# A change to a kernel

A Trainium2 kernel in raw Bass. Each change is traced through the code before it is run; then its result is given, and at the end why.

## The inputs

From the reference program:

~~~python
D_MODEL = 1024
BATCH = 1
SEQ = 1024
DEPTH = 1
N_MIXERS = 2
EPS = 1e-6
ATT_Q_HEADS = 16
ATT_KV_HEADS = 4
ATT_GROUP = ATT_Q_HEADS // ATT_KV_HEADS
ATT_HEAD_DIM = 64
WINDOW = 128
ATT_BLOCK = 128
REL_BUCKETS = 32
REL_MAX_DIST = 128
RET_HEADS = 4
RET_QK_DIM = D_MODEL // RET_HEADS
RET_V_DIM = 2 * RET_QK_DIM
RET_CHUNK = 128
ROPE_BASE = 10000.0
FFN_HIDDEN = -(-8 * D_MODEL // (3 * 256)) * 256
CHUNK = 64
N_MOD = 6
M_HEADS = 4
M_QK_DIM = 128
M_V_DIM = 256
M_QK_WIDTH = M_HEADS * M_QK_DIM
M_V_WIDTH = M_HEADS * M_V_DIM
CONV_WIDTH = 4
A_HEADS = 8
Q_LORA = 384
KV_LORA = 256
QK_NOPE = 128
QK_ROPE = 64
V_HEAD = 128
A_V_WIDTH = A_HEADS * V_HEAD
ROPE_THETA = 10000.0
Q_BLOCK = 128
N_BRANCHES = 2
IN_SIZES = (M_QK_WIDTH, M_QK_WIDTH, M_V_WIDTH, M_V_WIDTH, M_HEADS, M_HEADS,
            Q_LORA, KV_LORA, QK_ROPE, N_BRANCHES * D_MODEL)
D_IN = sum(IN_SIZES)
IN_SPLIT_POINTS = tuple(sum(IN_SIZES[:i + 1]) for i in range(len(IN_SIZES) - 1))
N_GROUPS = 4
def setup_inputs(seed=0):
    out = dict(first_inputs(seed))
    for name, value in second_inputs(seed + 1).items():
        if name != "x":
            out[name + "_2"] = value
    return out
def setup_inputs(seed=0):
    import zlib
    import numpy as np
    out = dict(_drawn_inputs(seed))
    spreads = {}
    factors = {'att_sink': 64.0,
     'mix_norm_pre': 3.931,
     'mix_norm_post': 2.864,
     'ffn_norm_pre': 2.675,
     'ffn_norm_post': 3.423,
     'mod_b_2': 3.458,
     'norm1_g_2': 8.0,
     'conv_b_2': 8.0,
     'igate_b_2': 64.0,
     'fgate_b_2': 7.545,
     'q_norm_g_2': 8.0,
     'kv_norm_g_2': 8.0,
     'w_uq_2': 3.751,
     'norm2_g_2': 5.39,
     'b_group_2': 7.762,
     'b_router_2': 8.0,
     'final_norm_g_2': 7.517}
    for name, (base, spread) in spreads.items():
        noise = np.random.default_rng([zlib.crc32(name.encode()), seed]).standard_normal(out[name].shape)
        drawn = base * np.exp(spread * noise) if base else spread * noise
        out[name] = __import__('jax').numpy.asarray(drawn.astype(out[name].dtype))
    for name, factor in factors.items():
        out[name] = (out[name] * factor).astype(out[name].dtype)
    return out
~~~

## The kernel

This version passes the check below. Parts that the changes do not touch are left out, as marked.

~~~python
from contextlib import ExitStack
import numpy as np
import concourse.bass as bass
from concourse import mybir
F32 = mybir.dt.float32
F32R = mybir.dt.float32r
I32 = mybir.dt.int32
U32 = mybir.dt.uint32
ACT = mybir.ActivationFunctionType
ALU = mybir.AluOpType
AX = mybir.AxisListType
P = 128
D = 1024
KD = D // P
S = 1024
NB = S // P
HALF = 512
EPS = 1e-6
FFN = 2816
KF = FFN // P
KIB = 1024
BASE = 16512
X_AT = BASE
A_AT = X_AT + 32 * KIB
B_AT = A_AT + 64 * KIB
W_AT = B_AT + 64 * KIB
C_AT = W_AT + 24 * KIB
FREE_AT = C_AT + 4 * KIB
# ... lines 29 to 33 left out
        self.psum = ctx.enter_context(nc.psum_tensor("psum", [P, 8, HALF], F32))
        at = C_AT
        self.ones = self.place("ones", [P, P], F32, at)
        self.ident = self.place("ident", [P, P], F32, at + 512)
        self.mod = self.place("mod", [P, 96], F32, at + 1024)
        self.gains = self.place("gains", [P, 8, KD], F32, at + 1408)
        self.act_c = self.place("act_c", [P, 2 * KD], F32, at + 1664)
        self.mod_bias = self.place("mod_bias", [P, 96], F32, at + 1792)
        self.eps = self.place("eps", [P, 1], F32, at + 2176)
        self.x = self.place("x_res", [P, KD, S], F32, X_AT)
    def place(self, name, shape, dt, at):
        return self.nc.alloc_sbuf_tensor_at(name, shape, dt, offset=at)
    def sem(self, name):
        s = self.nc.alloc_semaphore(name=name)
        self.sems.append(s)
        return s
# ... lines 50 to 53 left out
    def weights(self, name, kw, raw_at=None):
        at = W_AT if raw_at else W_AT + 8 * kw
        raw = self.place(name + "_w_raw", [P, 2, kw], F32, raw_at or W_AT)
# ... lines 57 to 61 left out
    def __init__(self, chip, name, w_dram, cond_at, mod_at, places, cols=384):
        self.chip, self.w_dram, self.cond_at, self.mod_at, self.COLS = chip, w_dram, cond_at, mod_at, cols
        self.w = (chip.place(name + "_w0", [P, self.SPLIT, self.COLS], F32, places[0]),
                  chip.place(name + "_w1", [P, KD - self.SPLIT, self.COLS], F32, places[1]))
        self.acc = chip.place(name + "_acc", [P, self.COLS], F32, FREE_AT)
        self.w_in, self.summed, self.turned = (chip.sem(f"{name}_{x}") for x in ("w_in", "summed", "turned"))
    def on_sp(self, sp, t):
        sp.wait_ge(self.summed, KD * t + KD)
        cut = self.SPLIT * self.COLS
        for w, part in zip(self.w, (slice(0, cut), slice(cut, KD * self.COLS))):
            sp.dma_start(w[:].rearrange("p k n -> p (k n)"),
                         self.w_dram[ds(t), :, part].rearrange("s p n -> p (s n)")).then_inc(self.w_in, 16)
# ... lines 74 to 98 left out
        at = self.mod_at
# ... lines 100 to 102 left out
    root, done = (chip.sem(f"{name}_{s}") for s in ("root", "done"))
    sums = chip.psum[:, bank:bank + n // HALF, :].rearrange("p h t -> p (h t)")
    def on_dve(dve):
        dve.wait_ge(root, 1)
        nc.vector.reciprocal(out[:], out[:]).then_inc(done, 1)
        dve.wait_ge(done, 1)
    def on_act(act):
        act.wait_ge(summed, 1)
        nc.scalar.activation(out[:], sums, ACT.Sqrt, scale=1.0 / width, bias=chip.eps[:, 0:1]).then_inc(root, 1)
    return on_dve, on_act
def norm_modulate(chip, name, xs, n_k, n, load_x=None, update=None, gain=None, scale_col=None, shift_col=None,
                  hi=None, lo=None, store_x=None, whole=None, beside=None):
# ... lines 115 to 123 left out
    x_in = [chip.sem(f"{name}_x_in{u}") for u in range(4)]
# ... lines 125 to 254 left out
def gemm(chip, name, w_dram, n_m, n_k, hi, lo, n, banks_read, on_act=None, on_dve=None, on_pool=None,
         on_sp=None, on_pe=None, start=None, end=None, chunks=1, raw_at=None, halves=None):
# ... lines 257 to 384 left out
def project(chip, name, w_dram, n_k, hi, lo, n, y, acc, post_gain, gate_col, chunks=1, raw_at=None, load_x=None, beside=None, halves=None):
    nc = chip.nc
    sq = [chip.place(f"{name}_sq{u}", [P, n], F32, FREE_AT + (5 + 4 * u) * KIB) for u in range(2)]
    coef = chip.place(name + "_coef", [P, KD], F32, FREE_AT + 13 * KIB + 256)
    squared, added, copied, coef_made = (chip.sem(f"{name}_{x}") for x in ("squared", "added", "copied", "coef_made"))
    x_in = chip.sem(name + "_x_in")
    def start_sp(sp):
        if load_x is not None:
            sp.dma_start(chip.x[:], load_x).then_inc(x_in, 16)
# ... lines 394 to 407 left out
    def on_act(act, j, u, sums, used, done):
        act.wait_ge(used, done)
        act.wait_ge(added, 2 * j + u + 1)
        nc.scalar.activation(sq[u][:], sums, ACT.Square).then_inc(squared, 1)
        if gate_col is None:
            nc.scalar.copy(tile_of(y, 2 * j + u), sums).then_inc(copied, 1)
        else:
            nc.scalar.activation(tile_of(y, 2 * j + u), sums, ACT.Identity, scale=coef[:, ds(2 * j + u)]).then_inc(copied, 1)
# ... lines 416 to 422 left out
    def on_dve(dve, j, u, sums, used, done):
        if beside:
            beside.on_dve(nc.vector, 2 * j + u)
        dve.wait_ge(squared, 2 * j + u + 3)
        dve.wait_ge(added, 2 * j + u + 2)
        nc.vector.tensor_tensor(acc[:], acc[:], sq[u][:], ALU.add).then_inc(added, 1)
# ... lines 429 to 446 left out
        silu_made, gated_made, hi_made, lo_made = (chip.sem(f"{nm}_{s}") for s in ("silu", "gated_", "g_hi_made", "g_lo_made"))
        def start_act(act):
            act.sem_inc(silu_made, 1)
        def on_act(act, j, u, sums, used, done):
            if u == 0:
                act.wait_ge(used, done)
                act.wait_ge(gated_made, j + 1)
                nc.scalar.activation(silu[:], sums, ACT.Silu).then_inc(silu_made, 1)
# ... lines 455 to 479 left out
def token_major(chip, pe, a_hi, a_lo, w_hi, w_lo, n_k, width, before, summed, bank=0):
# ... lines 481 to 489 left out
class BandWeights:
    KW = KD * P
    def __init__(self, chip, w_dram):
        self.nc, self.w_dram = chip.nc, w_dram
        self.raw = chip.place("ba_raw", [P, 2, self.KW], F32, B_AT + 24 * KIB)
        self.hi = chip.place("ba_w_hi", [P, 3, self.KW], F32R, W_AT)
        self.lo = chip.place("ba_w_lo", [P, 3, self.KW], F32R, W_AT + 12 * KIB)
        self.w_in = [chip.sem(f"ba_w_in{u}") for u in range(2)]
        self.hi_made, self.lo_made = chip.sem("ba_hi_made"), chip.sem("ba_lo_made")
# ... lines 499 to 509 left out
def opening(chip, A, h_hi, h_lo, v, bias, bias_table_dram, weights):
# ... lines 511 to 513 left out
    SH, SC = 0, KD
# ... lines 515 to 530 left out
    turned = chip.place("bias_turned", [P, AH, BAND], F32, B_AT + 32 * KIB)
# ... lines 532 to 535 left out
    x_in, sc_in, sh_in = ([chip.sem(f"op_{n}_in{u}") for u in range(4)] for n in ("x", "sc", "sh"))
# ... lines 537 to 707 left out
            v_.tensor_copy(bias[:], turned[:, :, ::-1]).then_inc(q["bias"], 1)
def band_attention(chip, weights, sink_dram, h_hi, h_lo, bias, v, y):
# ... lines 710 to 726 left out
    MX, NM, RS, RD = range(4)
# ... lines 728 to 737 left out
        def _(sp):
            sp.dma_start(sinks[:], sink_dram.broadcast_to([P, AH])).then_inc(sink_in, 16)
            with sp.Fori(1, AG) as g:
                for m in range(3):
                    weights.load(sp, g, m)
# ... lines 743 to 888 left out
    def __init__(self, chip, name, y, hi, lo, n_k, slot=0):
        self.nc, self.y, self.hi, self.lo, self.n_k, self.slot = chip.nc, y, hi, lo, n_k, slot
        self.hi_made, self.lo_made = chip.sem(name + "_hi_made"), chip.sem(name + "_lo_made")
    def on_act(self, act):
        for k in range(self.n_k):
            self.nc.scalar.copy(self.hi[:, k, :], self.y[:, k, :]).then_inc(self.hi_made, 1)
    def on_dve(self, dve):
        for k in range(self.n_k):
            dve.wait_ge(self.hi_made, k + 1)
            self.nc.vector.tensor_tensor(self.lo[:, k, :], self.y[:, k, :], self.hi[:, k, :].bitcast(F32),
                                         ALU.subtract).then_inc(self.lo_made, 1)
# ... lines 900 to 907 left out
    copied = chip.sem("lat_copied")
    def on_act(act, j, u, sums, used, done):
        act.wait_ge(used, done)
        nc.scalar.copy(tile_of(lat, 2 * j + u), sums).then_inc(copied, 1)
# ... lines 912 to 916 left out
    turned = chip.place("rk_turned", [P, S], F32, W_AT + 12 * KIB)
    loaded, made, folded = chip.sem("rk_loaded"), chip.sem("rk_made"), chip.sem("rk_folded")
    def on_sp(sp):
        sp.dma_start(table[:], rope_dram).then_inc(loaded, 16)
        sp.dma_start(fold[:], fold_dram).then_inc(loaded, 16)
    def on_dve(dve):
        dve.wait_ge(loaded, 32)
        nc.vector.tensor_tensor(turned[:], lat1, table[:], ALU.mult).then_inc(made, 1)
        dve.wait_ge(folded, 1)
        nc.vector.tensor_copy(key[:], chip.psum[:, 4:6, :].rearrange("p h t -> p (h t)"))
# ... lines 927 to 932 left out
def latent_attention(chip, w_dram, cq, ckv, table, key, y):
    nc = chip.nc
    WQ, WR, WK, WV, WN = 0, Q_K * P, 2 * Q_K * P, (2 * Q_K + KV_K) * P, (2 * Q_K + 2 * KV_K) * P
    raw = chip.place("la_raw", [P, WN], F32, W_AT)
# ... lines 937 to 950 left out
    MX, NM, RS, RD = range(4)
# ... lines 952 to 956 left out
    def two(b):
        return chip.psum[:, b:b + 2, :].rearrange("p h t -> p (h t)")
    with nc.Block() as block:
        @block.sync
        def _(sp):
            with sp.Fori(0, MH) as h:
                sp.wait_ge(lo_made, h + 1)
                sp.dma_start(raw[:], w_dram[ds(h), :, :].rearrange("h p n -> p (h n)")).then_inc(w_in, 16)
        @block.gpsimd
        def _(pool):
            pool.sem_inc(lo_made, 1)
            with pool.Fori(0, MH) as h:
                pool.wait_ge(hi_made, h + 1)
                nc.gpsimd.tensor_tensor(w_lo[:], raw[:], w_hi[:].bitcast(F32), ALU.subtract).then_inc(lo_made, 1)
# ... lines 971 to 1097 left out
XH, XV, TAPS = 4, 2, 4
def gate_rows(chip, gates, bias_dram, rows_dram, g_cols):
    nc = chip.nc
    r = chip.place("gr_rows", [XH, 7, S], F32, B_AT)
    bias = chip.place("gr_bias", [XH, 2], F32, FREE_AT)
    ONE, LI, F, T, B, G, M = range(7)
    g_blocks = chip.place("gr_blocks", [XH * NB, P], F32, FREE_AT + KIB)
    loaded, step, stored, g_in, g_turned = (chip.sem("gr_" + s) for s in ("loaded", "step", "stored", "g_in", "g_turned"))
    with nc.Block() as block:
        @block.sync
        def _(sp):
            sp.dma_start(bias[:], bias_dram).then_inc(loaded, 16)
            sp.wait_ge(step, 14)
            for i, row in enumerate((M, T, G)):
                sp.dma_start(rows_dram[i, :, :], r[:, row, :]).then_inc(stored, 16)
            sp.wait_ge(stored, 48)
            sp.dma_start(g_blocks[:], rows_dram[2, :, :].rearrange("h (n p) -> (h n) p", p=P)).then_inc(g_in, 16)
        @block.tensor
        def _(pe):
            pe.wait_ge(g_in, 16)
            nc.tensor.transpose(chip.psum[:, 0, 0:XH * NB], g_blocks[:], chip.ident[0:XH * NB, 0:XH * NB]).then_inc(g_turned, 1)
# ... lines 1119 to 1150 left out
def mlstm(chip, w_dram, wv_dram, conv_dram, rows_dram, g_cols, h_hi, h_lo, y):
    nc = chip.nc
    KW, VW, NT = KD * P, XV * P, 4
# ... lines 1154 to 1156 left out
    raw = chip.place("ml_raw", [P, 2, KW], F32, X_AT + 4 * KIB)
# ... lines 1158 to 1188 left out
    def two(b):
        return chip.psum[:, b:b + 2, :].rearrange("p h t -> p (h t)")
# ... lines 1191 to 1394 left out
def merge(chip, name, w_dram, h, branch, out, part_dram, last, halves):
    nc = chip.nc
    th = chip.place(name + "_th", [P, S], F32, FREE_AT)
    mix = chip.place(name + "_mix", [P, 2, S], F32, FREE_AT + 4 * KIB)
    part = chip.place(name + "_part", [P, S], F32, FREE_AT + 12 * KIB)
    th_made, mixed, part_in, stored, added = (chip.sem(f"{name}_{x}") for x in ("th_made", "mixed", "part_in", "stored", "added"))
# ... lines 1401 to 1412 left out
    def on_dve(dve, j, u, sums, used, done):
# ... lines 1414 to 1431 left out
    def start_sp(sp):
        if not last:
            sp.sem_inc(stored, 16)
# ... lines 1435 to 1440 left out
def gated_output(chip, w_dram, hi, lo, gate_col, load_x, halves):
# ... lines 1442 to 1444 left out
    sq = [chip.place(f"go_sq{u}", [P, S], F32, FREE_AT + (8 + 4 * u) * KIB) for u in range(2)]
    halved, added, squared, summed = (chip.sem("go_" + x) for x in ("halved", "added", "squared", "summed"))
    x_in = [chip.sem(f"go_x_in{u}") for u in range(2)]
    def start_sp(sp):
        for u in range(2):
            sp.sem_inc(x_in[u], 16)
    def on_sp(sp, j, u):
        m = 2 * j + u
        sp.wait_ge(halves.lo_made, m + 1)
        sp.wait_ge(x_in[u], 16 * j + 16)
        sp.dma_start(tile_of(chip.x, m), load_x[:, ds(m), :].rearrange("p m t -> p (m t)")).then_inc(x_in[u], 16)
    def start_act(act):
        act.sem_inc(summed, 1)
    def on_act(act, j, u, sums, used, done):
        act.wait_ge(added, 2 * j + u + 3)
        act.wait_ge(summed, 2 * j + u + 1)
        nc.scalar.activation(sq[u][:], tile_of(chip.x, 2 * j + u), ACT.Square).then_inc(squared, 1)
# ... lines 1462 to 1467 left out
    def on_dve(dve, j, u, sums, used, done):
# ... lines 1469 to 1473 left out
        dve.wait_ge(summed, 2 * j + u + 1)
        nc.vector.tensor_tensor(acc[:], acc[:], sq[1 - u][:], ALU.add).then_inc(summed, 1)
    gemm(chip, "go", w_dram, KD, KD, hi, lo, S, lambda pe, j, u: pe.wait_ge(added, 2 * j + u + 1),
         on_act=on_act, on_dve=on_dve, on_sp=on_sp, start={"act": start_act, "dve": start_dve, "sp": start_sp}, halves=halves)
    return acc, sq[1]
G, EPG, TOPK, DE = 4, 8, 2, 256
NE = G * EPG
N_MORE = (TOPK * S - NE) // P
# ... lines 1482 to 1489 stand in the diff
    rstd = chip.place("n3_rstd", [P, S], F32, W_AT + 12 * KIB)
    wr = chip.place("ro_wr", [P, KD, N_OUT], F32, W_AT)
    br = chip.place("ro_br", [N_OUT, 1], F32, W_AT + 2 * KIB)
    coef = chip.place("n3_coef", [P, KD], F32, W_AT + 2 * KIB + 64)
    at = W_AT + 3 * KIB
    s8 = chip.place("ro_s8", [P, 16, NB], F32, at)
    g4 = chip.place("ro_g4", [P, 3, NB, G], F32, at + KIB)
    e8 = chip.place("ro_e8", [P, 5, NB, EPG], F32, at + 2 * KIB)
# ... lines 1498 to 1504 stand in the diff
    both = chip.place("ro_both", [P, TOPK, NB, NE], F32, FREE_AT + 9 * KIB)
    blk = chip.place("ro_blk", [P, N_MORE, NE], F32, FREE_AT + 11 * KIB)
# ... lines 1507 to 1510 left out
    at = FREE_AT + 16 * KIB
    iota = chip.place("ro_iota", [P, P], F32, at)
    upper = chip.place("ro_upper", [P, P], F32, at + 512)
    tok = chip.place("ro_tok", [P, TOPK, NB], F32, at + KIB)
    row = chip.place("ro_row", [P, 1], F32, at + KIB + 64)
# ... lines 1516 to 1526 stand in the diff
    def two(b):
        return chip.psum[:, b:b + 2, :].rearrange("p h t -> p (h t)")
# ... lines 1529 to 1532 left out
    with nc.Block() as block:
        @block.sync
        def _(sp):
            sp.dma_start(wr[:].rearrange("p k n -> p (k n)"), wr_dram).then_inc(q["small_in"], 16)
            sp.dma_start(br[:], br_dram).then_inc(q["small_in"], 16)
# ... lines 1538 to 1552 stand in the diff
                nc.gpsimd.iota(tok[:, c, :], pattern=[[TOPK * P, NB]], base=c - TOPK * S, channel_multiplier=TOPK,
# ... lines 1554 to 1561 left out
            pool.wait_ge(q["bits"], 7)
# ... lines 1563 to 1569 stand in the diff
                if t >= 2:
                    pe.wait_ge(q["copied"], t - 1)
# ... lines 1572 to 1575 left out
                mm.then_inc(q["turned"], 1)
            for n in range(2):
# ... lines 1578 to 1586 stand in the diff
                    mm = nc.tensor.matmul(chip.psum[0:N_OUT, 2 + n, :], wr[:, k, :], half(h[:, k, :], n),
# ... lines 1588 to 1593 left out
            mm.then_inc(q["logits"], 1)
# ... lines 1595 to 1614 left out
        def _(act):
            def copy(t):
                act.wait_ge(q["turned"], t + 1)
                i = t - NB
                if i >= 2:
                    act.wait_ge(t_stored[i % 2], 16 * (i // 2))
                nc.scalar.copy(x_tm[:, t, :] if t < NB else tm[:, i % 2, :], two(4 + 2 * (t % 2))).then_inc(q["copied"], 1)
            def whole(n):
                for k in range(KD):
                    act.wait_ge(q["t"], KD * n + k + 1)
                    nc.scalar.activation(half(h[:, k, :], n), tt[k % 4][:], ACT.Identity, scale=coef[:, k:k + 1],
                                         bias=chip.mod[:, shift_col + k:shift_col + k + 1]).then_inc(q["whole"], 1)
            nc.scalar.activation(warm[:], chip.ones[:, 0:1], ACT.Sqrt)
            for n in range(2):
                act.wait_ge(q["summed"], n + 1)
                nc.scalar.activation(half(rstd, n), chip.psum[:, n, :], ACT.Sqrt, scale=1.0 / D, bias=chip.eps[:, 0:1])\
# ... lines 1631 to 1636 stand in the diff
                copy(t)
            whole(1)
            act.wait_ge(q["small_in"], 32)
            for n in range(2):
                act.wait_ge(q["product"], n + 1)
                nc.scalar.activation(half(lgt, n), chip.psum[0:N_OUT, 2 + n, :], ACT.Identity, bias=br[:, 0:1]).then_inc(q["lgt"], 1)
# ... lines 1643 to 1645 left out
            nc.scalar.activation(g4[:, 1, :, :], g4[:, 0, :, :], ACT.Exp).then_inc(q["exps"], 1)
            nc.scalar.activation(s8[:, 7, :], s8[:, 6, :], ACT.Exp).then_inc(q["exps"], 1)
        @block.vector
        def _(dve):
            n_links = [0]
            def link(instruction):
                n_links[0] += 1
                instruction.then_inc(q["link"], 1)
# ... lines 1654 to 1659 stand in the diff
                dve.wait_ge(q["rstd"], n + 1)
                for k in range(KD):
                    if KD * n + k >= 4:
                        dve.wait_ge(q["whole"], KD * n + k - 3)
# ... lines 1664 to 1690 left out
            v.tensor_tensor(m, o32[:, 0, :, :], o32[:, 1, :, :], ALU.add).then_inc(q["m_made"], 1)
# ... lines 1692 to 1697 left out
            v.tensor_tensor(o32[:, 3, :, :], csum[:].rearrange("p e t -> p t e"), m, ALU.subtract).then_inc(q["before"], 1)
# ... lines 1699 to 1701 left out
            dve.sem_inc(q["exps"], 1)
# ... lines 1703 to 1722 left out
            link(v.tensor_reduce(slot[:], both[:].rearrange("p c t e -> p (c t) e"), axis=AX.X, op=ALU.add))
            link(v.tensor_copy(slot_i[:, 0, :], slot[:]))
# ... lines 1725 to 1731 stand in the diff
                link(v.tensor_tensor(of_blk[:, js, :], iota[:, 0:N_BLK].rearrange("p (o n) -> p o n", o=1).broadcast_to(wide),
# ... lines 1733 to 1735 left out
                v.tensor_tensor(of_blk[:, js, :], of_blk[:, js, :], col(tok[:, c, :]).broadcast_to(wide),
                                ALU.mult).then_inc(q["hot"], 1)
# ... lines 1738 to 1741 left out
            v.tensor_copy(more_rows[:], blk_e[:, 1, :])
# ... lines 1743 to 1755 stand in the diff
        order.append(more)
        more += 1
        for _ in range(2):
# ... lines 1759 to 1762 left out
class ExpertWeights:
    CH, GC, DC = 1024, 4, 2
    def __init__(self, chip, gu_dram, d_dram):
# ... lines 1766 to 1768 left out
        self.d_raw = [chip.place(f"ex_d_raw{u}", [P, self.DC * self.CH], F32, at)
                      for u, at in enumerate((A_AT + 48 * KIB, B_AT + 48 * KIB, B_AT + 16 * KIB))]
# ... lines 1771 to 1777 stand in the diff
            engine.wait_ge(more, 16 * (e - NE + 1))
        else:
            engine.wait_ge(own[i % 3], 16 * sum(k % 3 == i % 3 and self.order[k] < NE for k in range(i + 1)))
# ... lines 1781 to 1784 left out
    def load_more_g(self, pool, i, rows):
        pool.indirect_dma_start(out=self.g_raw[i % 3][:], out_offset=None, in_=self.gu_dram[:, :],
                                in_offset=bass.IndirectOffsetOnAxis(ap=rows, axis=0),
                                bounds_check=NE * P - 1, oob_is_err=False).then_inc(self.more_g_in, 16)
    def load_more_d(self, pool, i, rows):
# ... lines 1790 to 1796 stand in the diff
    LAST = N_BLK - 1
# ... lines 1798 to 1804 left out
    sil = chip.place("ex_silu", [P, DE], F32, FREE_AT + 8 * KIB)
    a_tm = chip.place("ex_a", [P, DE], F32, FREE_AT + 9 * KIB)
# ... lines 1807 to 1815 stand in the diff
    def flat(t, i):
# ... lines 1817 to 1826 left out
            engine.wait_ge(q["d_lo_made"], DC * (i - 2))
# ... lines 1828 to 1833 stand in the diff
                    raw.load_g(sp, i, order[i])
# ... lines 1835 to 1856 stand in the diff
                if i + 3 <= LAST and order[i + 3] >= NE:
# ... lines 1858 to 1865 left out
                    store(i - 1)
# ... lines 1867 to 1872 stand in the diff
                pe.wait_ge(x_in[i % 3], 16 * (i // 3 + 1))
# ... lines 1874 to 1878 left out
                mm.then_inc(q["x_turned"], 1)
# ... lines 1880 to 1894 left out
            def down(i):
# ... lines 1896 to 1899 left out
                for n in range(DC):
# ... lines 1901 to 1905 left out
                    mm.then_inc(q["d_used"], 1)
            def turn_a(i):
                pe.wait_ge(q["a_made"], i + 1)
                for n in range(DC):
# ... lines 1910 to 1915 stand in the diff
                if i >= 1:
# ... lines 1917 to 1922 left out
        def _(act):
# ... lines 1924 to 1972 left out
                    copy_out(i - 1)
# ... lines 1974 to 1979 stand in the diff
                dve.wait_ge(q["g_hi_made"], GC * i + n + 1)
# ... lines 1981 to 1989 left out
            def split_a(i):
                dve.wait_ge(q["a_hi_made"], i + 1)
                nc.vector.tensor_tensor(a_lo[:, i % 2, :], psum_a(i), a_hi[:, i % 2, :].bitcast(F32),
                                        ALU.subtract).then_inc(q["a_lo_made"], 1)
            def gated(i):
# ... lines 1995 to 2004 stand in the diff
                    split_a(i - 1)
# ... lines 2006 to 2013 left out
                    split_g(i + 1, 3)
# ... lines 2015 to 2107 stand in the diff
        low = 32 * KIB
        bias_rows = nc.dram_tensor("bias_rows", [AH, HALF], F32).ap()
        x_mid = nc.dram_tensor("x_mid", [P, KD, S], F32).ap()
# ... lines 2111 to 2117 stand in the diff
        h = pair("h1", A_AT)
        bias = chip.place("bias", [P, AH, BAND], F32, X_AT)
# ... lines 2120 to 2161 left out
        squares = gated_output(chip, A["w_out"], merged_s[0], merged_s[1], 64, x_mid,
                     halves=Halves(chip, "me_s", merged, merged_s[0], merged_s[1], KD))
# ... lines 2164 to 2180 stand in the diff
        return w.reshape(chunks, n_k, P, n_m, P).transpose(3, 0, 2, 1, 4).reshape(n_m * chunks, P, n_k * P)
# ... lines 2182 to 2224 left out
    gains = [columns(I[k][0]) for k in ("mix_norm_pre", "mix_norm_post", "ffn_norm_pre", "ffn_norm_post",
# ... lines 2226 to 2246 left out
        "w_route": row_tiles(np.concatenate([I["w_group_2"][0], I["w_router_2"][0]], 1)),
# ... lines 2248 to 2265 left out
~~~

## The check

Each version is built for the chip and then run in the instruction-level simulator with its race detector on. The run must end, and the outputs must be finite and agree with the reference within bounds. A version can fail by a data race, a semaphore race, a deadlock, NaN or inf, wrong values, a read of memory that it has not written, or a refusal by the build. The simulator fills memory that was never written with NaN and refuses most reads of bytes that still belong to an earlier tile.

## Change 1, to the kernel above

~~~diff
--- before.py
+++ after.py
@@ -1482,8 +1482,8 @@
 N_BLK = NE + N_MORE
 N_OUT = G + NE
 FAR = 1000.0
-def norm_route(chip, gain, scale_col, shift_col, wr_dram, br_dram, h, h_tm_dram, x_tm, weights, more_rows, place_ids, token_ids,
-               xg, raw, squares):
+def norm_route(chip, gain, scale_col, shift_col, wr_dram, br_dram, h, h_tm_dram, x_tm, slot_w, more_rows, token_ids,
+               xg, raw, squares, sums_dram, gate_col, gate_r, weights, in_blk, of_blk):
     nc = chip.nc
     x = chip.x
     tt = [chip.place(f"n3_t{u}", [P, HALF], F32, B_AT + (56 + 2 * u) * KIB) for u in range(4)]
@@ -1498,7 +1498,7 @@
     prod = chip.place("ro_prod", [P, NB, G, EPG], F32, at + 4 * KIB)
     lgt = chip.place("ro_logits_t", [N_OUT, S], F32, W_AT + 8 * KIB)
     o32 = chip.place("ro_o32", [P, 6, NB, NE], F32, FREE_AT)
-    c32 = chip.place("ro_c32", [P, 5, NE], F32, FREE_AT + 6 * KIB)
+    c32 = chip.place("ro_c32", [P, 5, NE], F32, FREE_AT + 14 * KIB)
     n32 = chip.place("ro_n32", [P, 2, NE], I32, FREE_AT + 6 * KIB + 640)
     keep = chip.place("ro_keep", [P, NE, NB], F32, FREE_AT + 7 * KIB)
     csum = chip.place("ro_csum", [P, NE, NB], F32, FREE_AT + 8 * KIB)
@@ -1516,11 +1516,13 @@
     own = chip.place("ro_own", [P, NE], F32, at + KIB + 128)
     beyond = chip.place("ro_beyond", [P, NE], F32, at + KIB + 256)
     warm = chip.place("ro_warm", [P, 1], F32, at + KIB + 384)
-    in_blk = chip.place("ro_in_blk", [P, TOPK * NB, P], F32, X_AT)
-    of_blk = chip.place("ro_of_blk", [P, TOPK * NB, N_BLK], F32, X_AT + 8 * KIB)
+    place_ids = chip.place("ro_place", [P, N_BLK], I32, at + KIB + 480)
+    zero = chip.place("ro_zero", [P, D // 4], F32, at + 2 * KIB)
+    diag = xg[2][:].rearrange("p (k t) -> p k t", k=KD)
     tm = chip.place("ro_tm", [P, 2, D], F32, X_AT + 16 * KIB)
     names = ("small_in", "bits", "coef", "summed", "root", "rstd", "t", "whole", "product", "lgt",
-             "logits", "turned", "copied", "exps", "link", "m_made", "before", "ranked", "hot", "placed")
+             "logits", "turned", "copied", "exps", "link", "m_made", "before", "ranked", "hot", "placed",
+             "zero_made", "zeroed", "cleared", "ids", "diag_made", "spread", "gate_made")
     q = {n: chip.sem("ro_" + n) for n in names}
     t_stored = [chip.sem(f"ro_t_stored{u}") for u in range(2)]
     GL, EL = slice(0, G), slice(G, N_OUT)
@@ -1538,15 +1540,19 @@
             for i in range(2):
                 raw.load_g(sp, i, i)
                 raw.load_d(sp, i, i)
+            sp.wait_ge(q["zero_made"], 1)
+            for c in range(4):
+                sp.dma_start(sums_dram[:, c * (D // 4):(c + 1) * (D // 4)].rearrange("(i p) d -> p i d", p=P),
+                             zero[:].rearrange("p (o d) -> p o d", o=1).broadcast_to([P, NB, D // 4])).then_inc(q["zeroed"], 16)
             for i in range(NB):
                 sp.wait_ge(q["copied"], NB + i + 1)
                 sp.dma_start(h_tm_dram[i * P:(i + 1) * P, :], tm[:, i % 2, :]).then_inc(t_stored[i % 2], 16)
             raw.load_g(sp, 2, 2)
             raw.load_d(sp, 2, 2)
-            for u in range(2):
-                sp.wait_ge(t_stored[u], 16 * NB // 2)
+            sp.wait_ge(q["zeroed"], 64)
         @block.gpsimd
         def _(pool):
+            nc.gpsimd.memset(zero[:], 0.0).then_inc(q["zero_made"], 1)
             nc.gpsimd.iota(iota[:], pattern=[[1, P]], base=0, channel_multiplier=0,
                            allow_small_or_imprecise_dtypes=True).then_inc(q["bits"], 1)
             for c in range(TOPK):
@@ -1563,7 +1569,15 @@
             nc.gpsimd.affine_select(out=upper[:], in_=upper[:], compare_op=ALU.is_gt, fill=0.0, base=0,
                                     pattern=[[1, P]], channel_multiplier=-1).then_inc(q["bits"], 1)
             for u in range(3):
-                nc.gpsimd.memset(xg[u][:], 0.0)
+                if u == 2:
+                    pool.wait_ge(q["spread"], 1)
+                nc.gpsimd.memset(xg[u][:], 0.0).then_inc(q["cleared"], 1)
+            pool.wait_ge(q["cleared"], 3)
+            pool.wait_ge(q["ids"], 2)
+            for u in range(2):
+                pool.wait_ge(t_stored[u], 16 * NB // 2)
+            for i in range(3):
+                raw.gather(nc.gpsimd, i, xg, h_tm_dram, token_ids)
         @block.tensor
         def _(pe):
             def turn(t):
@@ -1578,9 +1592,15 @@
                 nc.tensor.matmul(chip.psum[:, n, :], chip.ones[:], half(squares[0], n), start=True, stop=False)
                 nc.tensor.matmul(chip.psum[:, n, :], chip.ones[:], half(squares[1], n), start=False, stop=True)\
                     .then_inc(q["summed"], 1)
+            pe.wait_ge(q["diag_made"], 1)
+            for n in range(2):
+                mm = nc.tensor.matmul(chip.psum[:, 2 + n, :], chip.ones[:], diag[:, 4 * n:4 * n + 4, :].rearrange("p k t -> p (k t)"),
+                                      start=True, stop=True)
+            mm.then_inc(q["spread"], 1)
             for t in range(4):
                 turn(t)
             pe.wait_ge(q["small_in"], 32)
+            pe.wait_ge(q["gate_made"], 1)
             for n in range(2):
                 for k in range(KD):
                     pe.wait_ge(q["whole"], KD * n + k + 1)
@@ -1631,6 +1651,8 @@
                     .then_inc(q["root"], 1)
             for t in range(2):
                 copy(t)
+            act.wait_ge(q["spread"], 1)
+            nc.scalar.copy(gate_r[:], two(2)).then_inc(q["gate_made"], 1)
             act.wait_ge(q["coef"], 1)
             whole(0)
             for t in range(2, 4):
@@ -1654,6 +1676,9 @@
                 dve.wait_ge(q["link"], n_links[0])
             v = nc.vector
             v.scalar_tensor_tensor(coef[:], chip.mod[:, scale_col:scale_col + KD], 1.0, gain, ALU.add, ALU.mult).then_inc(q["coef"], 1)
+            v.tensor_tensor(diag, chip.ident[:].rearrange("p (o t) -> p o t", o=1).broadcast_to([P, KD, P]),
+                            chip.mod[:, gate_col:gate_col + KD].rearrange("p (k o) -> p k o", o=1).broadcast_to([P, KD, P]),
+                            ALU.mult).then_inc(q["diag_made"], 1)
             for n in range(2):
                 dve.wait_ge(q["root"], n + 1)
                 v.reciprocal(half(rstd, n), half(rstd, n)).then_inc(q["rstd"], 1)
@@ -1725,7 +1750,6 @@
             link(v.tensor_scalar(slot_i[:, 1, :], slot_i[:, 0, :], 7, None, ALU.logical_shift_right))
             link(v.tensor_scalar(slot_i[:, 2, :], slot_i[:, 0, :], P - 1, None, ALU.bitwise_and))
             link(v.tensor_copy(slot_f[:], slot_i[:, 1:3, :]))
-            dve.wait_ge(q["turned"], NB)
             for c in range(TOPK):
                 js = slice(c * NB, (c + 1) * NB)
                 wide = [P, NB, N_BLK]
@@ -1743,13 +1767,13 @@
             dve.wait_ge(q["exps"], 3)
             link(v.tensor_reduce(s8[:, 3, :], g4[:, 1, :, :], axis=AX.X, op=ALU.add))
             link(v.scalar_tensor_tensor(s8[:, 4, :], s8[:, 7, :], 1.0, s8[:, 3, :], ALU.add, ALU.mult))
-            link(v.reciprocal(s8[:, 5, :], s8[:, 4, :]))
-            link(v.tensor_copy(weights[:, :, 0], s8[:, 5, :]))
-            v.tensor_tensor(weights[:, :, 1], s8[:, 5, :], s8[:, 7, :], ALU.mult)
+            link(v.reciprocal(weights[:, 0, :], s8[:, 4, :]))
+            link(v.tensor_tensor(weights[:, 1, :], weights[:, 0, :], s8[:, 7, :], ALU.mult))
             dve.wait_ge(q["placed"], 1)
-            link(v.tensor_scalar(of_blk[:, 0, :], chip.psum[:, 3, 0:N_BLK], float(TOPK * S), None, ALU.add))
-            link(v.tensor_copy(place_ids[:], of_blk[:, 0, :]))
-            v.tensor_scalar(token_ids[:], place_ids[:], 1, None, ALU.logical_shift_right)
+            link(v.tensor_scalar(blk[:, 0:2, :].rearrange("p b e -> p (b e)")[:, 0:N_BLK], chip.psum[:, 3, 0:N_BLK], float(TOPK * S), None, ALU.add))
+            v.tensor_copy(place_ids[:], blk[:, 0:2, :].rearrange("p b e -> p (b e)")[:, 0:N_BLK]).then_inc(q["ids"], 1)
+            dve.wait_ge(q["ids"], 1)
+            v.tensor_scalar(token_ids[:], place_ids[:], 1, None, ALU.logical_shift_right).then_inc(q["ids"], 1)
 def expert_order():
     order, own, more = [0, 1, 2], 3, NE
     while len(order) < N_BLK:
@@ -1771,7 +1795,12 @@
         self.g_in = [chip.sem(f"ex_g_in{u}") for u in range(3)]
         self.d_in = [chip.sem(f"ex_d_in{u}") for u in range(3)]
         self.more_g_in, self.more_d_in = chip.sem("ex_more_g_in"), chip.sem("ex_more_d_in")
+        self.x_in = [chip.sem(f"ex_x_in{u}") for u in range(3)]
         self.order = expert_order()
+    def gather(self, pool, i, xg, h_tm_dram, token_ids):
+        pool.indirect_dma_start(out=xg[i % 3][:], out_offset=None, in_=h_tm_dram[:, :],
+                                in_offset=bass.IndirectOffsetOnAxis(ap=token_ids[:, self.order[i]:self.order[i] + 1], axis=0),
+                                bounds_check=S - 1, oob_is_err=False).then_inc(self.x_in[i % 3], 16)
     def wait_in(self, engine, i, own, more):
         e = self.order[i]
         if e >= NE:
@@ -1790,7 +1819,7 @@
         pool.indirect_dma_start(out=self.d_raw[i % 3][:], out_offset=None, in_=self.d_dram[:, :],
                                 in_offset=bass.IndirectOffsetOnAxis(ap=rows, axis=0),
                                 bounds_check=NE * P - 1, oob_is_err=False).then_inc(self.more_d_in, 16)
-def experts(chip, raw, xg, h_tm_dram, out_dram, more_rows, place_ids, token_ids):
+def experts(chip, raw, xg, h_tm_dram, sums_dram, more_rows, token_ids, slot_w, weights, in_blk, of_blk, combine):
     nc = chip.nc
     CH, GC, DC = raw.CH, raw.GC, raw.DC
     order = raw.order
@@ -1807,9 +1836,11 @@
     a_hi = chip.place("ex_a_hi", [P, 2, DE], F32R, FREE_AT + 10 * KIB)
     a_lo = chip.place("ex_a_lo", [P, 2, DE], F32R, FREE_AT + 12 * KIB)
     names = ("x_turned", "x_hi_made", "x_lo_made", "g_hi_made", "g_lo_made", "g_used", "d_hi_made", "d_lo_made",
-             "d_used", "silu_made", "a_made", "a_turned", "a_hi_made", "a_lo_made", "o_made")
+             "d_used", "silu_made", "a_made", "a_turned", "a_hi_made", "a_lo_made", "o_made",
+             "hot", "weighed")
     q = {n: chip.sem("ex_" + n) for n in names}
-    x_in = [chip.sem(f"ex_x_in{u}") for u in range(3)]
+    x_in = raw.x_in
+    of_blk_w = chip.place("ex_of_blk_w", [P, TOPK * NB, N_BLK], F32, FREE_AT + 8 * KIB)
     stored = [chip.sem(f"ex_stored{u}") for u in range(2)]
     def cols(t, c):
         return t[:, c * CH:(c + 1) * CH]
@@ -1828,6 +1859,7 @@
     with nc.Block() as block:
         @block.sync
         def _(sp):
+            combine.start_sp(sp)
             for i in range(3, N_BLK + 1):
                 if i < N_BLK and order[i] < NE:
                     g_free(sp, i)
@@ -1835,22 +1867,20 @@
                 if i >= 4 and order[i - 1] < NE:
                     d_free(sp, i - 1)
                     raw.load_d(sp, i - 1, order[i - 1])
+            combine.on_sp(sp)
         @block.gpsimd
         def _(pool):
             def gather(i):
-                if i >= 3:
-                    pool.wait_ge(q["x_turned"], i - 2)
-                nc.gpsimd.indirect_dma_start(out=xg[i % 3][:], out_offset=None, in_=h_tm_dram[:, :],
-                                             in_offset=bass.IndirectOffsetOnAxis(ap=token_ids[:, order[i]:order[i] + 1], axis=0),
-                                             bounds_check=S - 1, oob_is_err=False).then_inc(x_in[i % 3], 16)
+                pool.wait_ge(q["x_turned"], i - 2)
+                raw.gather(nc.gpsimd, i, xg, h_tm_dram, token_ids)
             def store(i):
                 pool.wait_ge(q["o_made"], i + 1)
-                nc.gpsimd.indirect_dma_start(out=out_dram[:, :],
-                                             out_offset=bass.IndirectOffsetOnAxis(ap=place_ids[:, order[i]:order[i] + 1], axis=0),
-                                             in_=o[:, i % 2, :], in_offset=None,
-                                             bounds_check=TOPK * S - 1, oob_is_err=False).then_inc(stored[i % 2], 16)
-            for i in range(3):
-                gather(i)
+                if i >= 1:
+                    pool.wait_ge(stored[1 - i % 2], 16 * ((i + 1) // 2))
+                nc.gpsimd.indirect_dma_start(out=sums_dram[:, :],
+                                             out_offset=bass.IndirectOffsetOnAxis(ap=token_ids[:, order[i]:order[i] + 1], axis=0),
+                                             in_=o[:, i % 2, :], in_offset=None, bounds_check=S - 1, oob_is_err=False,
+                                             compute_op=ALU.add).then_inc(stored[i % 2], 16)
             for i in range(N_BLK):
                 if i + 3 <= LAST:
                     gather(i + 3)
@@ -1867,6 +1897,7 @@
             store(LAST)
             pool.wait_ge(stored[0], 16 * ((N_BLK + 1) // 2))
             pool.wait_ge(stored[1], 16 * (N_BLK // 2))
+            pool.sem_inc(combine.ready, 1)
         @block.tensor
         def _(pe):
             def turn_x(i):
@@ -1910,6 +1941,11 @@
                     mm = nc.tensor.transpose(psum_a(i)[:, n * P:(n + 1) * P], a_tm[:, n * P:(n + 1) * P], chip.ident[:])
                 mm.then_inc(q["a_turned"], 1)
             turn_x(0)
+            pe.wait_ge(q["hot"], 1)
+            for i in range(TOPK * NB):
+                mm = nc.tensor.matmul(chip.psum[:, 7, 0:N_BLK], in_blk[:, i, :], of_blk_w[:, i, :],
+                                      start=(i == 0), stop=(i == TOPK * NB - 1))
+            mm.then_inc(q["weighed"], 1)
             turn_x(1)
             for i in range(N_BLK):
                 gate_up(i)
@@ -1974,6 +2010,7 @@
             split_a(LAST)
             split_d(LAST, 1)
             copy_out(LAST)
+            combine.on_act(act)
         @block.vector
         def _(dve):
             def split_g(i, n):
@@ -1995,10 +2032,17 @@
                 dve.wait_ge(q["silu_made"], i + 1)
                 if i >= 1:
                     dve.wait_ge(q["a_turned"], i)
-                nc.vector.tensor_tensor(a_tm[:], chip.psum[:, i % 2, DE:2 * DE], sil[:], ALU.mult).then_inc(q["a_made"], 1)
+                nc.vector.scalar_tensor_tensor(a_tm[:], chip.psum[:, i % 2, DE:2 * DE], slot_w[:, order[i]:order[i] + 1], sil[:],
+                                               ALU.mult, ALU.mult).then_inc(q["a_made"], 1)
+            nc.vector.scalar_tensor_tensor(of_blk_w[:], of_blk[:], 0.0, weights[:].rearrange("p c t -> p (c t)")
+                                           .rearrange("p (t o) -> p t o", o=1).broadcast_to([P, TOPK * NB, N_BLK]),
+                                           ALU.is_lt, ALU.mult).then_inc(q["hot"], 1)
             for n in range(GC):
                 split_g(0, n)
+            dve.wait_ge(q["hot"], 1)
             split_x(0)
+            dve.wait_ge(q["weighed"], 1)
+            nc.vector.tensor_copy(slot_w[:], chip.psum[:, 7, 0:N_BLK])
             for i in range(N_BLK):
                 more = i < LAST
                 if i >= 1:
@@ -2015,93 +2059,70 @@
                 split_d(i, 0)
             split_a(LAST)
             split_d(LAST, 1)
-def combine(chip, x_tm, weights, outs_dram, gate_col, final_dram, out_dram):
-    nc = chip.nc
-    gate_r = chip.place("co_gate", [P, D], F32, X_AT)
-    fin_r = chip.place("co_final", [P, D], F32, X_AT + 4 * KIB)
-    diag = chip.place("co_diag", [P, KD, P], F32, X_AT + 8 * KIB)
-    e = chip.place("co_e", [P, 2, TOPK, D], F32, X_AT + 12 * KIB)
-    mixed = chip.place("co_mixed", [P, 2, D], F32, B_AT)
-    y = chip.place("co_y", [P, 2, D], F32, B_AT + 8 * KIB)
-    sq = chip.place("co_sq", [P, D], F32, B_AT + 16 * KIB)
-    st = chip.place("co_stats", [P, 4, NB], F32, B_AT + 20 * KIB)
-    names = ("fin_in", "diag", "spread", "gate_made", "link", "summed", "var", "root", "made")
-    q = {n: chip.sem("co_" + n) for n in names}
-    e_in = [chip.sem(f"co_e_in{u}") for u in range(2)]
-    out_done = [chip.sem(f"co_out{u}") for u in range(2)]
-    with nc.Block() as block:
-        @block.sync
-        def _(sp):
-            sp.dma_start(fin_r[:], final_dram.broadcast_to([P, D])).then_inc(q["fin_in"], 16)
-            for i in range(NB):
-                sp.wait_ge(q["made"], i + 1)
-                sp.dma_start(out_dram[i * P:(i + 1) * P, :], y[:, i % 2, :]).then_inc(out_done[i % 2], 16)
-            for u in range(2):
-                sp.wait_ge(out_done[u], 16 * NB // 2)
-        @block.tensor
-        def _(pe):
-            pe.wait_ge(q["diag"], 1)
-            for h in range(2):
-                mm = nc.tensor.matmul(chip.psum[:, h, :], chip.ones[:], diag[:, 4 * h:4 * h + 4, :].rearrange("p k q -> p (k q)"),
-                                      start=True, stop=True)
-            mm.then_inc(q["spread"], 1)
-        @block.gpsimd
-        def _(pool):
-            for i in range(NB):
-                if i >= 2:
-                    pool.wait_ge(q["link"], 4 * (i - 1))
-                pool.dma_start(e[:, i % 2, :, :].rearrange("p c d -> p (c d)"),
-                               outs_dram[i * TOPK * P:(i + 1) * TOPK * P, :].rearrange("(p c) d -> p (c d)", c=TOPK))\
-                    .then_inc(e_in[i % 2], 16)
-        @block.scalar
-        def _(act):
-            for i in range(NB):
-                act.wait_ge(q["link"], 4 * i + 4)
-                if i >= 1:
-                    act.wait_ge(q["root"], 2 * i)
-                nc.scalar.activation(sq[:], mixed[:, i % 2, :], ACT.Square, accum_out=st[:, 0, i:i + 1]).then_inc(q["summed"], 1)
-                act.wait_ge(q["var"], 2 * i + 1)
-                nc.scalar.activation(st[:, 2, i:i + 1], st[:, 1, i:i + 1], ACT.Sqrt).then_inc(q["root"], 2)
-        @block.vector
-        def _(dve):
-            nc.vector.tensor_tensor(diag[:], chip.ident[:].rearrange("p (o q) -> p o q", o=1).broadcast_to([P, KD, P]),
-                                    chip.mod[:, gate_col:gate_col + KD].rearrange("p (k o) -> p k o", o=1).broadcast_to([P, KD, P]),
-                                    ALU.mult).then_inc(q["diag"], 1)
-            dve.wait_ge(q["spread"], 1)
-            nc.vector.tensor_copy(gate_r[:], chip.psum[:, 0:2, :].rearrange("p h t -> p (h t)")).then_inc(q["gate_made"], 1)
-            dve.wait_ge(q["gate_made"], 1)
-            dve.wait_ge(q["fin_in"], 16)
-            v = nc.vector
-            n_links = [0]
-            def link(instruction):
-                n_links[0] += 1
-                instruction.then_inc(q["link"], 1)
-                dve.wait_ge(q["link"], n_links[0])
-            def mix(i):
-                u = i % 2
-                dve.wait_ge(e_in[u], 16 * (i // 2) + 16)
-                if i >= 2:
-                    dve.wait_ge(q["made"], i - 1)
-                m = mixed[:, u, :]
-                link(v.tensor_scalar(m, e[:, u, 0, :], weights[:, i, 0:1], None, ALU.mult))
-                link(v.scalar_tensor_tensor(m, e[:, u, 1, :], weights[:, i, 1:2], m, ALU.mult, ALU.add))
-                link(v.tensor_tensor(m, m, gate_r[:], ALU.mult))
-                link(v.tensor_tensor(m, m, x_tm[:, i, :], ALU.add))
-            def finish(i):
-                u = i % 2
-                dve.wait_ge(q["summed"], i + 1)
-                v.tensor_scalar(st[:, 1, i:i + 1], st[:, 0, i:i + 1], 1.0 / D, EPS, ALU.mult, ALU.add).then_inc(q["var"], 1)
-                dve.wait_ge(q["root"], 2 * i + 2)
-                v.reciprocal(st[:, 3, i:i + 1], st[:, 2, i:i + 1]).then_inc(q["var"], 1)
-                dve.wait_ge(q["var"], 2 * i + 2)
-                if i >= 2:
-                    dve.wait_ge(out_done[u], 16 * (i // 2))
-                v.scalar_tensor_tensor(y[:, u, :], mixed[:, u, :], st[:, 3, i:i + 1], fin_r[:], ALU.mult, ALU.mult).then_inc(q["made"], 1)
-            mix(0)
-            for i in range(NB):
-                if i + 1 < NB:
-                    mix(i + 1)
-                finish(i)
+            combine.on_dve(dve)
+class Combine:
+    def __init__(self, chip, x_tm, gate_r, sums_dram, final_dram, out_dram):
+        self.chip, self.x_tm, self.gate_r, self.sums_dram, self.final_dram, self.out_dram = \
+            chip, x_tm, gate_r, sums_dram, final_dram, out_dram
+        self.fin_r = chip.place("co_final", [P, D], F32, FREE_AT + 14 * KIB)
+        self.e = chip.place("co_e", [P, NB, D], F32, A_AT + 32 * KIB)
+        self.mixed = chip.place("co_mixed", [P, 2, D], F32, B_AT)
+        self.y = chip.place("co_y", [P, 2, D], F32, B_AT + 8 * KIB)
+        self.sq = chip.place("co_sq", [P, D], F32, B_AT + 16 * KIB)
+        self.st = chip.place("co_stats", [P, 4, NB], F32, B_AT + 20 * KIB)
+        self.warm = chip.place("co_warm", [P, 1], F32, B_AT + 21 * KIB)
+        self.fin_in, self.ready, self.link, self.summed, self.var, self.root, self.made = \
+            (chip.sem("co_" + n) for n in ("fin_in", "ready", "link", "summed", "var", "root", "made"))
+        self.e_in = [chip.sem(f"co_e_in{i}") for i in range(NB)]
+        self.out_done = [chip.sem(f"co_out{u}") for u in range(2)]
+    def start_sp(self, sp):
+        sp.dma_start(self.fin_r[:], self.final_dram.broadcast_to([P, D])).then_inc(self.fin_in, 16)
+    def on_sp(self, sp):
+        sp.wait_ge(self.ready, 1)
+        for i in range(NB):
+            sp.dma_start(self.e[:, i, :], self.sums_dram[i * P:(i + 1) * P, :]).then_inc(self.e_in[i], 16)
+        for i in range(NB):
+            sp.wait_ge(self.made, i + 1)
+            sp.dma_start(self.out_dram[i * P:(i + 1) * P, :], self.y[:, i % 2, :]).then_inc(self.out_done[i % 2], 16)
+        for u in range(2):
+            sp.wait_ge(self.out_done[u], 16 * NB // 2)
+    def on_act(self, act):
+        nc, st = self.chip.nc, self.st
+        nc.scalar.activation(self.warm[:], self.chip.ones[:, 0:1], ACT.Sqrt)
+        for i in range(NB):
+            act.wait_ge(self.link, 2 * i + 2)
+            if i >= 1:
+                act.wait_ge(self.root, 2 * i)
+            nc.scalar.activation(self.sq[:], self.mixed[:, i % 2, :], ACT.Square, accum_out=st[:, 0, i:i + 1]).then_inc(self.summed, 1)
+            act.wait_ge(self.summed, i + 1)
+            nc.scalar.activation(st[:, 2, i:i + 1], st[:, 0, i:i + 1], ACT.Sqrt, scale=1.0 / D, bias=self.chip.eps[:, 0:1])\
+                .then_inc(self.root, 2)
+    def on_dve(self, dve):
+        v, st = self.chip.nc.vector, self.st
+        def mix(i):
+            dve.wait_ge(self.e_in[i], 16)
+            if i >= 2:
+                dve.wait_ge(self.made, i - 1)
+            m = self.mixed[:, i % 2, :]
+            v.tensor_tensor(m, self.e[:, i, :], self.gate_r[:], ALU.mult).then_inc(self.link, 1)
+            dve.wait_ge(self.link, 2 * i + 1)
+            v.tensor_tensor(m, m, self.x_tm[:, i, :], ALU.add).then_inc(self.link, 1)
+            dve.wait_ge(self.link, 2 * i + 2)
+        def finish(i):
+            u = i % 2
+            dve.wait_ge(self.root, 2 * i + 2)
+            v.reciprocal(st[:, 3, i:i + 1], st[:, 2, i:i + 1]).then_inc(self.var, 1)
+            dve.wait_ge(self.var, i + 1)
+            if i >= 2:
+                dve.wait_ge(self.out_done[u], 16 * (i // 2))
+            v.scalar_tensor_tensor(self.y[:, u, :], self.mixed[:, u, :], st[:, 3, i:i + 1], self.fin_r[:], ALU.mult, ALU.mult)\
+                .then_inc(self.made, 1)
+        mix(0)
+        dve.wait_ge(self.fin_in, 16)
+        for i in range(NB):
+            if i + 1 < NB:
+                mix(i + 1)
+            finish(i)
 def two_blocks(nc, A):
     with ExitStack() as ctx:
         chip = Chip(nc, ctx)
@@ -2111,7 +2132,7 @@
         part = nc.dram_tensor("merged_part", [KD, P, S], F32).ap()
         decay_rows = nc.dram_tensor("decay_rows", [3, XH, S], F32).ap()
         h_tm = nc.dram_tensor("h_token_major", [S, D], F32).ap()
-        outs = nc.dram_tensor("expert_out", [TOPK * S, D], F32).ap()
+        sums = nc.dram_tensor("expert_sums", [S, D], F32).ap()
         x_view = A["xT"].rearrange("(k p) t -> p k t", p=P)
         def pair(name, at):
             return (chip.place(name + "_hi", [P, KD, S], F32R, at), chip.place(name + "_lo", [P, KD, S], F32R, at + low))
@@ -2164,17 +2185,20 @@
         chip.renew_semaphores()
         whole = chip.place("h3", [P, KD, S], F32, B_AT)
         x_tm = chip.place("x_tm", [P, NB, D], F32, A_AT)
-        weights = chip.place("route_weights", [P, NB, TOPK], F32, A_AT + 60 * KIB)
-        more_rows = chip.place("more_rows", [P, N_MORE], I32, A_AT + 60 * KIB + 64)
-        place_ids = chip.place("place_ids", [P, N_BLK], I32, A_AT + 61 * KIB)
-        token_ids = chip.place("token_ids", [P, N_BLK], I32, A_AT + 61 * KIB + 256)
+        more_rows = chip.place("more_rows", [P, N_MORE], I32, C_AT + 2304)
+        slot_w = chip.place("slot_weights", [P, N_BLK], F32, C_AT + 2304 + 64)
+        token_ids = chip.place("token_ids", [P, N_BLK], I32, C_AT + 2304 + 256)
+        weights = chip.place("route_weights", [P, TOPK, NB], F32, C_AT + 2304 + 448)
+        in_blk = chip.place("in_blk", [P, TOPK * NB, P], F32, FREE_AT)
+        of_blk = chip.place("of_blk", [P, TOPK * NB, N_BLK], F32, W_AT + 8 * KIB)
+        gate_r = chip.place("gate_row", [P, D], F32, A_AT + 60 * KIB)
         raw = ExpertWeights(chip, A["w_experts_gu"], A["w_experts_d"])
         xg = [chip.place(f"ex_xg{u}", [P, D], F32, at)
               for u, at in enumerate((W_AT + 16 * KIB, W_AT + 20 * KIB, A_AT + 56 * KIB))]
-        norm_route(chip, chip.gains[:, 5, :], 80, 72, A["w_route"], A["b_route"], whole, h_tm, x_tm, weights, more_rows,
-                   place_ids, token_ids, xg, raw, squares)
-        experts(chip, raw, xg, h_tm, outs, more_rows, place_ids, token_ids)
-        combine(chip, x_tm, weights, outs, 88, A["final_gain"], A["out"])
+        norm_route(chip, chip.gains[:, 5, :], 80, 72, A["w_route"], A["b_route"], whole, h_tm, x_tm, slot_w, more_rows,
+                   token_ids, xg, raw, squares, sums, 88, gate_r, weights, in_blk, of_blk)
+        experts(chip, raw, xg, h_tm, sums, more_rows, token_ids, slot_w, weights, in_blk, of_blk,
+                Combine(chip, x_tm, gate_r, sums, A["final_gain"], A["out"]))
 def layouts(I):
     def feature_tiles(w, chunks=1):
         n_k, n_m = w.shape[0] // P // chunks, w.shape[1] // P
~~~

### Trace

1. Inventory of the hunks, in order.
- `norm_route` signature: gains `slot_w`, `sums_dram`, `gate_col`, `gate_r`, `in_blk`, `of_blk`; `place_ids` becomes local.
- `c32` moves from FREE_AT+6K to FREE_AT+14K.
- `place_ids` and `zero` are placed above FREE_AT+17K; `diag` is a view of `xg[2]`; seven semaphores are added.
- SP: zeroes `sums_dram`, waits `zeroed` 64, drops its final `t_stored` waits.
- Pool: memsets `zero`, holds the `xg[2]` memset behind `spread`, then issues the first three gathers.
- PE: spread matmuls into banks 2 and 3, and a `gate_made` wait before the router product. ACT: copies banks 2 and 3 to `gate_r`.
- DVE: builds `diag`, drops its `turned` wait, uses the new `weights` layout, makes ids through `blk`, increments `ids`.
- `ExpertWeights`: owns `x_in` and `gather`.
- `experts`: weights the hidden rows by `slot_w`, computes it through bank 7, and stores by accumulation.
- `Combine`: now runs inside the experts block, with eight `e` slots and `gate_r` supplied.
- `two_blocks`: new addresses for all the small tensors, `in_blk`, `of_blk` and `gate_r`.

2. Does the new top of SBUF fit? N_MORE = (2048-32)//128 = 15, so N_BLK = 47. FREE_AT = 16512 + 188*1024 = 209024. `zero` is 1024 bytes at FREE_AT+18K, ending at 209024 + 19456 = 228480, below 229376. `place_ids` is 188 bytes from at+1K+480 and ends at at+1K+668, before `zero` at at+2K. `warm` ends at 388, before 480. The space closes.

3. Small constants in C_AT: `eps` ends at 2180. `more_rows` is 60 bytes at 2304, `slot_w` 188 bytes from 2368 to 2556, `token_ids` 2560 to 2748, `weights` 2752 to 2816. All are disjoint and below 4096.

4. Does the spread order correctly? DVE writes `diag` and increments `diag_made`. PE waits for it, writes banks 2 and 3, then increments `spread`. ACT does `act.wait_ge(q["spread"], 1)` before reading `two(2)`. The router product overwrites the same banks only after `pe.wait_ge(q["gate_made"], 1)`. Turns use banks 4 to 7. For a cycle: ACT's copies 0 and 1 need turns 0 and 1, which need nothing from `gate_made`; turn 2 needs copied 1. No cycle forms. `ones.T @ diag` gives mod[t, 88+k] at column 128k+t, the order of `x_tm`.

5. Is `diag` cleared too early? Pool's third memset has `pool.wait_ge(q["spread"], 1)`, and MATMULs complete in program order, so both reads are over. All three memsets then reach `cleared` 3 before the gathers start.

6. The first gathers: `ids` gets 1 from `place_ids` and 1 from `token_ids`, so `ids` 2 means both exist. The `t_stored` waits are 16*8//2 = 64 each, matching four stores per parity. The removed SP waits are replaced by these. An empty slot gives 0 + 2048, shifted to 1024, above the bound 1023, so it is skipped over memset data.

7. Zeroing: `zero_made` precedes four DMAs, and the SP waits for 64. The accumulating stores come in the next block. Each adds 1024 columns per token row, and a block holds one expert's tokens, so indices do not repeat within a DMA.

8. Are the accumulating stores serial? The Trainium skill's DMA page says that a write landing during another accumulate of the same bytes is lost. Store 1 waits `stored[0]` 16; store 2 waits `stored[1]` 16; store 46 waits `stored[1]` 16*23. Each waits for its predecessor, and `ready` follows both totals, 16*24 and 16*23.

9. Is the weight mask right? `tok` is 2*token + c - 2048, at most -1, so `is_lt` 0 is 1 exactly where hot. `weights` flattens as c*NB + t, as `of_blk` does. Bytes: `of_blk_w` at FREE_AT+8K to about 10.94K shares `sil`, `a_tm` and `a_hi`. These are filled after `gate_up(0)`, which PE issues after the weighed matmuls. `of_blk` at W_AT+8K may share bytes with split buffers whose placements are left out; `dve.wait_ge(q["hot"], 1)` before `split_x(0)` suits such sharing, but this cannot be decided here.

10. `slot_w` is copied by DVE with no increment and read later by `gated(0)` on DVE. The `silu_made` wait there does not track that copy. The skill says a same-engine read-after-write is not made safe by queue order, though an intervening op removed staleness in its measurement. This stays possible, not established. Whether bank 7 meets `turn_x(1)` rests on left-out lines.

11. Now `Combine`'s addresses. `self.e = chip.place("co_e", [P, NB, D], F32, A_AT + 32 * KIB)`: 8 slots of 4096 bytes. Slot 0 is A+32K to A+36K, slot 3 is A+44K to A+48K, slot 7 is A+60K to A+64K. The raw weights and `xg[2]` at A+32K to A+60K are finished before `ready`, since the last store follows their consumers. But `gate_r = chip.place("gate_row", [P, D], F32, A_AT + 60 * KIB)` occupies A+60K to A+64K. That is exactly `e[:, 7, :]`.

12. Does a wait separate them? `on_sp` waits only for `ready`, then issues all eight loads with no wait between. The load of slot 7 writes the bytes of `gate_r`. On DVE, `mix(0)` waits only for `e_in[0]` 16 and `fin_in` comes later; it then runs `v.tensor_tensor(m, self.e[:, i, :], self.gate_r[:], ALU.mult)`. Nothing orders this read with load 7. The same holds for `mix(1)` to `mix(6)`. No line closes it.

13. The values: `mix(7)` waits `e_in[7]`, after which both operands are the same bytes, so the last 128 tokens get sums squared in place of sums times gate. Any earlier tile whose `mix` follows the landing is also gated by token sums. On a chip they would be finite and wrong.

14. Remainder of `Combine`: `fin_r` at FREE_AT+14K to 18K is loaded during the experts block, above `a_lo`, which ends at FREE_AT+14K. `link` counts 2i+1 and 2i+2 match two links per tile. The ACT root increments by 2, matching 2i+2. `made` and `out_done` guard `mixed` and `y`. These close.

15. Ranking: the overlap of `e[:, 7, :]` with `gate_r` is present on every schedule, and its unordered DMA write against the DVE reads would be met before the outputs are compared. The wrong values are its consequence. The unsignalled `slot_w` copy is weaker and would fall in the same class. The forecast is a data race in SBUF.

Verdict before the run: it fails with a data race (chance of passing: 3 in 100).

### Result

The version failed with a data race.

~~~text
RaceCondition: Single-core race (core 0)
READ(slot_weights_11003) without proper synchronization with prior op WRITE(slot_weights_11003) which is DVE instruction #2025, but this READ is only synchronized with DVE instructions through #2024.
Prior Instruction I-16310 : DVE TensorCopy wait:S[ex_weighed]>=1 out=[dt.float32@slot_weights_11003_set:[[47, 128], [1, 47]]] in=[dt.float32@psum_set+3584:[[4096, 128], [1, 47]]] 
Current Instruction I-16318 : DVE TensorScalarPtr wait:S[ex_silu_made]>=1 out=[dt.float32@ex_a_11615_set:[[256, 128], [1, 256]]] in=[dt.float32@psum_set+256:[[4096, 128], [1, 256]], dt.float32@slot_weights_11003_set:[[47, 128], [1, 1]], dt.float32@ex_silu_11614_set:[[256, 128], [1, 256]]] op0=AluOpType.mult reverse0=False op1=AluOpType.mult reverse1=False apply_transpose=False is_tensor_scalar_addr=False is_scalar_tensor_tensor=True is_tensor_tensor_scan=False negate_second_output=False  update:S[ex_a_made]++1
~~~

## Trying a fix

Step 10: DVE #2025 is the unsignalled `slot_w` copy; the TensorScalarPtr in `gated(0)` is synchronized through #2024. It needs a completion wait before the loop; `hot` supplies it. Separately, steps 11-13: slot 7 of `co_e` covers `gate_r`, so `co_e` moves to dead bytes.

~~~diff
--- before.py
+++ after.py
@@ -2043,5 +2043,6 @@
             split_x(0)
             dve.wait_ge(q["weighed"], 1)
-            nc.vector.tensor_copy(slot_w[:], chip.psum[:, 7, 0:N_BLK])
+            nc.vector.tensor_copy(slot_w[:], chip.psum[:, 7, 0:N_BLK]).then_inc(q["hot"], 1)
+            dve.wait_ge(q["hot"], 2)
             for i in range(N_BLK):
                 more = i < LAST
@@ -2066,5 +2067,5 @@
             chip, x_tm, gate_r, sums_dram, final_dram, out_dram
         self.fin_r = chip.place("co_final", [P, D], F32, FREE_AT + 14 * KIB)
-        self.e = chip.place("co_e", [P, NB, D], F32, A_AT + 32 * KIB)
+        self.e = chip.place("co_e", [P, NB, D], F32, B_AT + 32 * KIB)
         self.mixed = chip.place("co_mixed", [P, 2, D], F32, B_AT)
         self.y = chip.place("co_y", [P, 2, D], F32, B_AT + 8 * KIB)
~~~

DVE waits for `hot` 2 before any `gated`; PE's wait for `hot` 1 precedes `weighed`, which precedes the second increment. `co_e` ends at B_AT + 64 KiB, clear of `gate_r`, `x_tm` and the other tiles of `Combine`. Its loads follow `ready`, likely after every expert access there. Left-out placements or a later hidden fault remain the risk; a pass is likely. Chance of passing: 85 in 100.

The patched version passed the check.

The pass confirms the two hunks together; neither was tested alone, and the patched version was not run on a chip. The patch cures the fault and keeps the whole change. The wait could also stand in `gated`, ahead of its read of `slot_w`; that form was not run. Calling the new bytes of `co_e` "dead bytes" rests partly on left-out lines, as the forecast's "likely" concedes.

## Why change 1 failed

The Trainium skill's VectorE page decides: the DRAIN does not make a same-engine read-after-write safe. Before the change `gated` read no `slot_w`; the routing weights were applied in `combine`, a later block.

On a chip the harm is unclear. The skill page measured a `[P,1]` scalar read stale between consecutive DVE ops, and one intervening DVE op removed it. Lines between the copy and `gated(0)` are left out, so whether such an op stands there cannot be settled.

The trace in hindsight. The forecast was right. Its leading cause was not the reported one, though step 10 had found that pair.

Step 10 left the pair open in "This stays possible, not established". The message settles that the check counts it as a race. Step 15 is false in "weaker": this pair is met at `gated(0)`, before any `mix` of `Combine`.

The second fault, steps 11 to 13, holds by arithmetic. That race was not run: the check stopped earlier, and the patched version lacks the overlap, with `e` at B_AT+32K to B_AT+64K.

Steps 9, 10 and 11 rest partly on left-out lines (split buffers, bank 7, raw weights). The patched version keeps the placements of steps 9 and 10, so its pass clears them in the simulator. It moves `e`, so the raw weights of step 11 stay unsettled.

To carry over. When a change adds a write whose result a later instruction of the same engine reads, as a scalar operand or as a tensor, look for an explicit drain between the two, or for a wait before the reader that can pass only once the write has completed, either on the writer's own increment or through a chain that follows it. Rank a pair that has neither by where the reader stands in program order, ahead of faults in later stages.
